# A change to a kernel

A Trainium2 kernel in Tile for eight cores. Each change is traced through the code before it is run; then its result is given, and at the end why.

## The inputs

From the reference program:

~~~python
D_MODEL = 1024
BATCH = 1
SEQ = 1024
DEPTH = 1
HEAD_DIM = 64
FOX_HEADS = 8
FOX_WIDTH = FOX_HEADS * HEAD_DIM
DIFF_HEADS = 4
DIFF_QK_DIM = 64
DIFF_V_DIM = 2 * DIFF_QK_DIM
DIFF_WIDTH = DIFF_HEADS * DIFF_V_DIM
MIX_WIDTH = FOX_WIDTH + DIFF_WIDTH
D_FF = ((8 * D_MODEL + 767) // 768) * 256
BLOCK_Q = 128
EPS = 1e-6
NEG_INF = -1e30
SPLIT_SIZES = (
    FOX_WIDTH,
    FOX_WIDTH,
    FOX_WIDTH,
    FOX_HEADS,
    2 * DIFF_HEADS * DIFF_QK_DIM,
    2 * DIFF_HEADS * DIFF_QK_DIM,
    DIFF_WIDTH,
)
IN_WIDTH = sum(SPLIT_SIZES)
MIX_WIDTH_2 = D_MODEL
POOL_WIDTH = MIX_WIDTH_2 // 2
POOL_WINDOWS = (2, 4, 8, 16)
N_POOL_GROUPS = len(POOL_WINDOWS)
POOL_GROUP = POOL_WIDTH // N_POOL_GROUPS
NA_WIDTH = MIX_WIDTH_2 - POOL_WIDTH
NA_HEAD_DIM = 64
NA_HEADS = NA_WIDTH // NA_HEAD_DIM
GRID_W = 64
WIN_ROWS = 8
WIN_COLS = 16
COL_BLOCK = 16
COL_BAND = 2 * WIN_COLS
N_COL_BLOCKS = GRID_W // COL_BLOCK
D_FF_2 = 4 * D_MODEL
IN_WIDTH_2 = POOL_WIDTH + 3 * NA_WIDTH
def setup_float32(seed=0):
    out = dict(first_inputs(seed))
    for name, value in second_inputs(seed + 1).items():
        if name != "x":
            out[name + "_2"] = value
    return out
def setup_float32(seed=0):
    import zlib
    import numpy as np
    out = dict(_drawn_inputs(seed))
    spreads = {}
    factors = {'lambda_k1': 3.017,
     'lambda_q2': 3.182,
     'diff_norm_g': 4.685,
     'ffn_norm_g': 4.048,
     'norm_mix_g_2': 4.786,
     'norm_mlp_g_2': 3.349,
     'final_g_2': 2.875}
    for name, (base, spread) in spreads.items():
        noise = np.random.default_rng([zlib.crc32(name.encode()), seed]).standard_normal(out[name].shape)
        drawn = base * np.exp(spread * noise) if base else spread * noise
        out[name] = __import__('jax').numpy.asarray(drawn.astype(out[name].dtype))
    for name, factor in factors.items():
        out[name] = (out[name] * factor).astype(out[name].dtype)
    return out
def setup_inputs():
    return {k: jnp.asarray(v).astype(jnp.bfloat16) for k, v in setup_float32(0).items()}
~~~

## The kernel

This version passes the check below. Parts that the changes do not touch are left out, as marked.

~~~python
import concourse.bass as bass
from concourse import mybir
from concourse.kernels.custom_comms.mesh import tile_mesh_allgather_device, tile_mesh_alltoall_device
F32 = mybir.dt.float32
BF = mybir.dt.bfloat16
FH = mybir.dt.float16
AF = mybir.ActivationFunctionType
ALU = mybir.AluOpType
AX = mybir.AxisListType
G = [list(range(8))]
C8 = ("core_a", "core_b", "hbm")
EPS = 1e-6
NEG = -1e30
def input_shard_spec():
    return {
        "b_forget": (None, C8),
        "w_gate": (None, None, C8),
        "w_up": (None, None, C8),
        "w_down": (None, C8, None),
        "rpb_2": (None, C8, None, None),
        "w_up_2": (None, None, C8),
        "w_down_2": (None, C8, None),
    }
def kernel(tc, ins, outs):
    nc = tc.nc
    with (
        tc.sbuf_pool(name="cst", bufs=1) as cst,
        tc.sbuf_pool(name="wts", bufs=1) as wts,
        tc.sbuf_pool(name="big", bufs=1) as big,
        tc.sbuf_pool(name="wk", bufs=3) as wk,
        tc.psum_pool(name="ps", bufs=6) as psp,
        tc.psum_pool(name="tp", bufs=2) as tpp,
        tc.tile_pool(name="dr", bufs=1, space=bass.MemoryType.DRAM) as drp,
    ):
        _body(tc, nc, ins, outs, cst, wts, big, wk, psp, tpp, drp)
def _body(tc, nc, ins, outs, cst, wts, big, wk, psp, tpp, drp):
    def after(b, a):
        tc.add_manual_dep(b.ins, a.ins.name, mybir.DependencyInfo(mybir.DependencyClass.NoSync, mybir.DependencyReason.DATA), reason="order")
        return b
    def chain(*xs_):
        for a, b in zip(xs_, xs_[1:]):
            after(b, a)
        return xs_[-1]
    class InOrder:
        def __init__(self, eng):
            self.eng, self.on, self.last = eng, True, None
        def order(self, on):
            self.on, self.last = on, None
        def __getattr__(self, name):
            f = getattr(self.eng, name)
            def g(*a, **k):
                r = f(*a, **k)
                if self.on:
                    if self.last is not None:
                        after(r, self.last)
                    self.last = r
                return r
            return g
    V, A, P, T, S = nc.vector, nc.scalar, nc.gpsimd, InOrder(nc.tensor), nc.sync
    V = InOrder(V)
    V.order(False)
    def ps():
        return psp.tile([128, 512], F32, name="ps")
    def tpb(dt=FH):
        return tpp.tile([128, 1024], dt, name="tp")
    def tpf():
        return tpp.tile([128, 512], F32, name="tp")
    late = []
    A.preload_act_table_set("natural_log_exp_and_others")
    def col(name, ap, k):
        t_ = cst.tile([128, k], BF, name=name)
        (S if late else A).dma_start(out=t_[:], in_=ap.rearrange("(k p) -> p k", p=128))
        f_ = cst.tile([128, k], F32, name=name + "f")
        late.append(lambda: P.tensor_copy(f_[:], t_[:]))
        return f_
    def bcast(name, ap, n, eng=A):
        t_ = cst.tile([128, n], BF, name=name)
        eng.dma_start(out=t_[:], in_=ap.rearrange("(o n) -> o n", o=1).broadcast_to([128, n]))
        return t_
    x_d = ins["x"][0]
    xa = wts.tile([128, 8192], BF, name="xa")
    xs = [xa[:, t * 1024:(t + 1) * 1024] for t in range(8)]
    def load_x(ts_):
        for t in ts_:
            S.dma_start(out=xs[t], in_=x_d[t * 128:(t + 1) * 128, :])
    load_x(range(4))
    zw = cst.tile([128, 512], BF, name="zw")
    V.memset(zw[:], 0.0)
    def warm(n):
        p_ = ps()
        for _ in range(n):
            T.matmul(p_[:], lhsT=zw[:, 0:128], rhs=zw[:], start=True, stop=True)
    warm(5)
    ident = cst.tile([128, 128], BF, name="ident")
    identh = cst.tile([128, 128], FH, name="identh")
    identf = cst.tile([128, 128], F32, name="identf")
    onesb = cst.tile([128, 128], BF, name="onesb")
    onesf = cst.tile([128, 128], F32, name="onesf")
    epst = cst.tile([128, 1], F32, name="epst")
    P.memset(onesb[:], 1.0)
    P.affine_select(out=ident[:], in_=onesb[:], pattern=[[1, 128]], compare_op=ALU.is_equal, fill=0.0, base=0, channel_multiplier=-1)
    P.memset(onesf[:], 1.0)
    P.memset(epst[:], EPS)
    eps2 = cst.tile([128, 1], F32, name="eps2")
    P.memset(eps2[:], EPS * EPS)
    P.affine_select(out=identf[:], in_=onesf[:], pattern=[[1, 128]], compare_op=ALU.is_equal, fill=0.0, base=0, channel_multiplier=-1)
    g_mix = col("g_mix", ins["mix_norm_g"][0], 8)
    sp = S.partition_id()
    w_in = ins["w_in"][0].rearrange("(k p) n -> p k n", p=128)
    W0 = wts.tile([128, 3072], BF, name="W0")
# ... lines 111 to 114 left out
    WF = wts.tile([128, 8, 64], BF, name="WF")
    WD = wts.tile([128, 8, 128], BF, name="WD")
    WL = wts.tile([128, 8, 1], BF, name="WL")
# ... lines 118 to 122 left out
    WA = wts.tile([128, 8, 256], FH, name="WA")
    WV = wts.tile([128, 8, 193], FH, name="WV")
# ... lines 125 to 127 left out
    mhalf = cst.tile([128, 4], F32, name="mhalf")
    P.memset(mhalf[:], -0.5)
    trif = cst.tile([128, 128], F32, name="trif")
    P.affine_select(out=trif[:], in_=onesf[:], pattern=[[1, 128]], compare_op=ALU.is_ge, fill=0.0, base=0, channel_multiplier=-1)
    cmask = cst.tile([128, 128], BF, name="cmask")
    zb = cst.tile([128, 128], BF, name="zb")
    P.memset(zb[:], 0.0)
    P.affine_select(out=cmask[:], in_=zb[:], pattern=[[-1, 128]], compare_op=ALU.is_ge, fill=NEG, base=0, channel_multiplier=1)
    tab = cst.tile([128, 8, 2], F32, name="tab")
# ... lines 137 to 140 left out
    my = cst.tile([128, 2], F32, name="my")
    P.tensor_copy(my[:], tab[:, bass.ds(pp, 1), :].rearrange("p a b -> p (a b)"))
    vp = V.partition_id()
    hT = big.tile([128, 8, 1024], BF, name="hT")
    junk = wk.tile([128, 1024], BF, name="junk", bufs=1)
    ss8 = cst.tile([128, 8], F32, name="ss8")
    r8 = cst.tile([128, 8], F32, name="r8")
    rb = big.tile([128, 1024], F32, name="rb")
    def rsq(a_, name):
        l = wk.tile([128, a_.shape[1]], F32, name=name + "l", bufs=2)
        r = wk.tile([128, a_.shape[1]], F32, name=name, bufs=2)
        A.activation(out=l[:], in_=a_, func=AF.Ln, bias=epst[:, 0:1])
        A.activation(out=r[:], in_=l[:], func=AF.Exp, scale=-0.5)
        return r
    def pow_half(a_, n, name):
        r = wk.tile([128, n], F32, name=name, bufs=4)
        P.tensor_tensor(out=r[:], in0=a_, in1=mhalf[:, 0:n], op=ALU.pow)
        return r
    dv, ac = [], []
# ... lines 160 to 172 left out
    def sq_(t):
        ac.append(A.activation(out=junk[:], in_=xs[t], func=AF.Square, scale=1.0 / 32, accum_out=ss8[:, t:t + 1]))
    def rms(hf):
        c4 = slice(hf * 4, hf * 4 + 4)
        cs = slice(hf * 512, hf * 512 + 512)
        l = wk.tile([128, 4], F32, name="l8", bufs=2)
        ac.append(A.activation(out=l[:], in_=ss8[:, c4], func=AF.Ln, bias=epst[:, 0:1]))
        ac.append(A.activation(out=r8[:, c4], in_=l[:], func=AF.Exp, scale=-0.5))
        pb = ps()
        for j in range(4):
            t = hf * 4 + j
            T.matmul(pb[:, j * 128:(j + 1) * 128], lhsT=r8[:, t:t + 1].broadcast_to([128, 128]), rhs=identf[:], start=True, stop=True)
        ac.append(A.copy(rb[:, cs], pb[:]))
    qf = big.tile([128, 1024], FH, name="qf")
    kf = big.tile([128, 1024], FH, name="kf")
    qd = big.tile([128, 1024], FH, name="qd")
    kd = big.tile([128, 1024], FH, name="kd")
    vt = big.tile([128, 8, 194], FH, name="vt")
    z = big.tile([128, 8], F32, name="z")
    Ekd = big.tile([128, 8, 8], FH, name="Ekd")
# ... lines 193 to 195 left out
    Ekf = big.tile([128, 8, 8], FH, name="Ekf")
    P.tensor_copy(Ekf[:], Ekd[:])
    Ekn = big.tile([128, 8, 8], FH, name="Ekn")
    P.tensor_copy(Ekn[:], Ekd[:])
    pos = cst.tile([128, 8, 2], F32, name="pos")
    P.iota(pos[:, :, 0], pattern=[[128, 8]], base=0, channel_multiplier=0, allow_small_or_imprecise_dtypes=True)
    P.iota(pos[:, :, 1], pattern=[[0, 8]], base=0, channel_multiplier=1, allow_small_or_imprecise_dtypes=True)
    V.tensor_scalar(Ekd[:, :, 0:2], pos[:], my[:, 0:1], 1.0 / 64, op0=ALU.mult, op1=ALU.mult)
    def k_extras(E, kT, lo):
        pt = tpb()
        for t in range(8):
            T.transpose(pt[lo:lo + 8, t * 128:(t + 1) * 128], E[:, t, :], identh[:])
        for i in range(2):
            A.copy(kT[lo:lo + 8, i * 512:i * 512 + 512], pt[lo:lo + 8, i * 512:i * 512 + 512])
    def proj_qk(hf, qk):
        cs = slice(hf * 512, hf * 512 + 512)
        for wo, (a, b), sc in (((0, (qf, qd), 0.125), (128, (kf, kd), 1.0))[qk],):
            p_ = ps()
            for k in range(8):
                T.matmul(p_[:], lhsT=WA[:, k, wo:wo + 128], rhs=hT[:, k, cs], start=(k == 0), stop=(k == 7))
        def evac():
            for o_, lo in ((b, 64), (a, 0)):
                dv.append(V.scalar_tensor_tensor(out=o_[lo:lo + 64, cs], in0=p_[lo:lo + 64, :], scalar=sc, in1=rb[lo:lo + 64, cs], op0=ALU.mult, op1=ALU.mult))
        return evac
    def proj_v(ts_):
        for t in ts_:
            p_ = ps()
            for k in range(8):
                T.matmul(p_[:, 0:193], lhsT=hT[:, k, t * 128:(t + 1) * 128], rhs=WV[:, k, :], start=(k == 0), stop=(k == 7))
            A.activation(out=vt[:, t, 1:193], in_=p_[:, 0:192], func=AF.Copy, scale=r8[:, t:t + 1])
            V.scalar_tensor_tensor(out=z[:, t:t + 1], in0=p_[:, 192:193], scalar=r8[:, t:t + 1], in1=bfg[:], op0=ALU.mult, op1=ALU.add)
# ... lines 227 to 242 left out
    dv.append(V.tensor_tensor(out=WV[:, :, 0:64], in0=WF[:], in1=g_mix[:].unsqueeze(2).broadcast_to([128, 8, 64]), op=ALU.mult))
    dv.append(V.tensor_tensor(out=WV[:, :, 192:193], in0=WL[:], in1=g_mix[:].unsqueeze(2), op=ALU.mult))
# ... lines 245 to 257 left out
    Wo = wts.tile([128, 8, 1024], BF, name="Wo")
    S.dma_start(out=Wo[:], in_=ins["w_out"][0].rearrange("(k p) n -> p k n", p=128))
    Wgu = wts.tile([128, 16 * 352], BF, name="Wgu")
# ... lines 261 to 264 left out
    FT = (128, 128, 96)
    Wd = wts.tile([128, 3, 1024], BF, name="Wd")
    for i, n in enumerate(FT):
        S.dma_start(out=Wd[0:n, i, :], in_=ins["w_down"][0][i * 128:i * 128 + n, :])
    w_in2 = ins["w_in_2"][0].rearrange("(k p) n -> p k n", p=128)
    W2 = wts.tile([128, 8, 256], BF, name="W2")
    for o, c in ((0, 512), (64, 1024), (128, 1536), (192, 0)):
        S.dma_start(out=W2[:, :, o:o + 64], in_=w_in2[:, :, bass.ds(sp * 64 + c, 64)])
    Wo2 = wts.tile([128, 8, 1024], BF, name="Wo2")
    S.dma_start(out=Wo2[:], in_=ins["w_out_2"][0].rearrange("(k p) n -> p k n", p=128))
    Wp = wts.tile([128, 4, 128], BF, name="Wp")
    S.dma_start(out=Wp[:], in_=ins["w_pool_2"][0].rearrange("g c d -> c g d"))
    Wu2 = wts.tile([128, 8, 512], BF, name="Wu2")
    S.dma_start(out=Wu2[:], in_=ins["w_up_2"][0].rearrange("(k p) n -> p k n", p=128))
    Wd2 = wts.tile([128, 4, 1024], BF, name="Wd2")
    S.dma_start(out=Wd2[:], in_=ins["w_down_2"][0].rearrange("(k p) n -> p k n", p=128))
    g_ffn = col("g_ffn", ins["ffn_norm_g"][0], 8)
    g_dif = col("g_dif", ins["diff_norm_g"][0], 1)
    g_mix2 = col("g_mix2", ins["norm_mix_g_2"][0], 8)
    g_mlp2 = col("g_mlp2", ins["norm_mlp_g_2"][0], 8)
    psc = col("psc", ins["pool_scale_2"][0], 4)
    g_fin = col("g_fin", ins["final_norm_g"], 8)
    gfin2 = bcast("gfin2", ins["final_g_2"], 1024, S)
    gd8 = cst.tile([128, 1], F32, name="gd8")
    ggm = cst.tile([128, 8], F32, name="ggm")
    late.append(lambda: P.tensor_tensor(out=ggm[:], in0=g_fin[:], in1=g_mix2[:], op=ALU.mult))
    gsq = cst.tile([128, 8, 128], BF, name="gsq")
    gs8 = cst.tile([128, 8], F32, name="gs8")
    late.append(lambda: P.tensor_tensor(out=gs8[:], in0=g_fin[:], in1=g_fin[:], op=ALU.mult))
    late.append(lambda: P.tensor_scalar(gs8[:], gs8[:], EPS, None, op0=ALU.add))
    late.append(lambda: P.tensor_copy(gsq[:], gs8[:].unsqueeze(2).broadcast_to([128, 8, 128])))
    late.append(lambda: P.tensor_scalar(gd8[:], g_dif[:], 0.8, None, op0=ALU.mult))
    e12 = cst.tile([128, 2], F32, name="e12")
    for i in range(2):
        V.scalar_tensor_tensor(out=junk[:, 0:64], in0=lams[2 * i][:], scalar=1.0, in1=lams[2 * i + 1][:], op0=ALU.mult, op1=ALU.mult, accum_out=e12[:, i:i + 1])
    A.activation(out=e12[:], in_=e12[:], func=AF.Exp)
    nlam = cst.tile([128, 1], F32, name="nlam")
    V.tensor_tensor(out=nlam[:], in0=e12[:, 1:2], in1=e12[:, 0:1], op=ALU.subtract)
    V.tensor_scalar(nlam[:], nlam[:], -0.2, None, op0=ALU.add)
    def decay():
        az = wk.tile([128, 8], F32, name="az")
        V.scalar_tensor_tensor(out=az[:], in0=z[:], scalar=-1.0, in1=z[:], op0=ALU.mult, op1=ALU.max)
        A.activation(out=az[:], in_=az[:], func=AF.Exp, scale=-1.0)
        A.activation(out=az[:], in_=az[:], func=AF.Ln, bias=1.0)
        lf = wk.tile([128, 8], F32, name="lf")
        V.scalar_tensor_tensor(out=lf[:], in0=z[:], scalar=0.0, in1=az[:], op0=ALU.min, op1=ALU.subtract)
        inc = wk.tile([128, 8], F32, name="inc")
        V.tensor_tensor_scan(out=inc[:], data0=onesf[:, 0:8], data1=lf[:], initial=0.0, op0=ALU.mult, op1=ALU.add)
        V.tensor_tensor(out=inc[:], in0=inc[:], in1=lf[:], op=ALU.subtract)
        dec.append((lf, inc))
    def decay2():
        lf, inc = dec[0]
        pc = tpf()
        T.matmul(pc[:, 0:8], lhsT=trif[:], rhs=lf[:], start=True, stop=False)
        T.matmul(pc[:, 0:8], lhsT=onesf[:], rhs=inc[:], start=False, stop=True)
        r1 = wk.tile([128, 8], F32, name="r1", bufs=1)
        A.activation(out=r1[:], in_=pc[:, 0:8], func=AF.Copy, scale=-1.0 / 64)
        P.tensor_copy(Ekf[:, :, 0], r1[:])
        P.tensor_tensor(out=r1[:], in0=r1[:], in1=Ekf[:, :, 0], op=ALU.subtract)
        P.tensor_copy(Ekf[:, :, 1], r1[:])
        P.tensor_tensor(out=r1[:], in0=r1[:], in1=Ekf[:, :, 1], op=ALU.subtract)
        P.tensor_copy(Ekf[:, :, 2], r1[:])
    dec = []
    class Unit:
        def __init__(self, t, kts, qT, kT, rows, lo, Eq, bias_qk, bias_kq, vap, dv, lcol, out_ap):
            self.__dict__.update(locals())
            self.qs = slice(t * 128, (t + 1) * 128)
            self.ch = [kts[i:i + 4] for i in range(0, len(kts), 4)]
        def scores(self):
            nm = wk.tile([128, 1], F32, name="nm", bufs=4)
            mx = wk.tile([128, 2], F32, name="mx", bufs=4) if len(self.ch) > 1 else None
            for ci, c in enumerate(self.ch):
                p_ = ps()
                w = len(c) * 128
                b = self.bias_qk(c)
                T.matmul(p_[:, 0:w], lhsT=self.qT[self.rows, self.qs], rhs=self.kT[self.rows, c[0] * 128:c[0] * 128 + w], start=True, stop=(b is None))
                if b is not None:
                    off, bap, wid = b
                    T.matmul(p_[:, off:off + wid], lhsT=ident[:], rhs=bap, start=False, stop=True)
                if mx is None:
                    V.tensor_reduce(out=nm[:], in_=p_[:, 0:w], axis=AX.X, op=ALU.max, negate=True)
                else:
                    V.tensor_reduce(out=mx[:, ci:ci + 1], in_=p_[:, 0:w], axis=AX.X, op=ALU.max)
            if mx is not None:
                V.tensor_reduce(out=nm[:], in_=mx[:], axis=AX.X, op=ALU.max, negate=True)
            E = self.Eq[:, self.t, :]
            P.tensor_copy(E[:, 3:4], nm[:])
            self.anchor = P.tensor_tensor(out=E[:, 4:5], in0=nm[:], in1=E[:, 3:4], op=ALU.subtract).ins
        def maxima(self):
            lo = self.lo
            pt = tpb(BF)
            T.transpose(pt[lo:lo + 8, 0:128], self.Eq[:, self.t, :], ident[:])
            self.i_max = V.tensor_scalar(self.qT[lo:lo + 8, self.qs], pt[lo:lo + 8, 0:128], 1.0 / 64, None, op0=ALU.mult).ins
        def probs(self):
            self.PT = wk.tile([128, 1024], FH, name="PT", bufs=3)
            for ci, c in enumerate(self.ch):
                p_ = ps()
                for j, kt in enumerate(c):
                    b = self.bias_kq(kt)
                    o_ = p_[:, j * 128:(j + 1) * 128]
                    T.matmul(o_, lhsT=self.kT[self.rows, kt * 128:(kt + 1) * 128], rhs=self.qT[self.rows, self.qs], start=True, stop=(b is None))
                    if b is not None:
                        T.matmul(o_, lhsT=b, rhs=ident[:], start=False, stop=True)
                w = len(c) * 128
                self.i_exp = A.activation(out=self.PT[:, ci * 512:ci * 512 + w], in_=p_[:, 0:w], func=AF.Exp).ins
        def values(self):
            po = tpf()
            n = len(self.kts)
            dv = self.dv
            for i, kt in enumerate(self.kts):
                T.matmul(po[:, 0:dv + 1], lhsT=self.PT[:, i * 128:(i + 1) * 128], rhs=self.vap(kt), start=(i == 0), stop=(i == n - 1))
            rl = wk.tile([128, 1], F32, name="rl", bufs=4)
            V.reciprocal(rl[:], po[:, self.lcol:self.lcol + 1])
            o0 = 1 if self.lcol == 0 else 0
            A.activation(out=self.out_ap, in_=po[:, o0:o0 + dv], func=AF.Copy, scale=rl[:, 0:1])
    def attend(units, hooks, mid, dummies):
        n = len(units)
        for i in range(n + 5):
            for f in hooks.get(i, ()):
                f()
            if i < n:
                units[i].scores()
            if 0 <= i - 2 < n:
                units[i - 2].maxima()
            for f in mid.get(i, ()):
                f()
            if i in dummies:
                warm(dummies[i])
            if 0 <= i - 3 < n:
                units[i - 3].probs()
            if 0 <= i - 4 < n:
                units[i - 4].values()
    def new_Eq(name):
        Eq = big.tile([128, 8, 8], BF, name=name)
        P.memset(Eq[:], 0.0)
        P.memset(Eq[:, :, 0:3], 4096.0)
        return Eq
    def causal_qk(t):
        return lambda c: ((t - c[0]) * 128, cmask[:], 128) if c[-1] == t else None
    def causal_kq(t):
        return lambda kt: cmask[:] if kt == t else None
    def tables():
        zf = cst.tile([64, 19 * 96], BF, name="zf")
        P.memset(zf[:], 0.0)
        Qd = drp.tile([64 * 19 * 96], BF, name="Qd")
        qt = Qd[:]
        S.dma_start(out=qt.rearrange("(q f) -> q f", q=64), in_=zf[:])
        rp = ins["rpb_2"][0][0]
        S.dma_start(
            out=bass.AP(tensor=qt.tensor, offset=qt.offset + 2 * 96 + 1, ap=[[19 * 96 + 1, 64], [96, 15], [1, 31]]),
            in_=rp.unsqueeze(0).broadcast_to([64, 15, 31]),
        )
        TB = cst.tile([128, 18, 64], BF, name="TB")
        q3 = qt.rearrange("(q s f) -> q s f", q=64, f=96)
        for i in range(2):
            S.dma_start(out=TB[i * 64:(i + 1) * 64, :, :], in_=q3[:, 1 - i:19 - i, 16:80])
        c0 = cst.tile([128, 1], F32, name="c0")
        for i in range(2):
            P.iota(c0[i * 64:(i + 1) * 64, :], pattern=[[0, 1]], base=-8, channel_multiplier=1, allow_small_or_imprecise_dtypes=True)
        P.tensor_scalar(c0[:], c0[:], 0.0, 48.0, op0=ALU.max, op1=ALU.min)
        kc = cst.tile([128, 64], F32, name="kc")
        P.iota(kc[:], pattern=[[1, 64]], base=0, channel_multiplier=0, allow_small_or_imprecise_dtypes=True)
        P.tensor_scalar(kc[:], kc[:], c0[:, 0:1], None, op0=ALU.subtract)
        ok = cst.tile([128, 64], F32, name="ok")
        P.tensor_scalar(ok[:], kc[:], 0.0, None, op0=ALU.is_ge)
        P.tensor_scalar(kc[:], kc[:], 15.0, None, op0=ALU.is_le)
        P.tensor_tensor(out=ok[:], in0=ok[:], in1=kc[:], op=ALU.mult)
        ng = cst.tile([128, 64], F32, name="ng")
        P.tensor_scalar(ng[:], ok[:], 1.0, -NEG, op0=ALU.subtract, op1=ALU.mult)
        P.tensor_tensor(out=TB[:], in0=TB[:], in1=ok[:].unsqueeze(1).broadcast_to([128, 18, 64]), op=ALU.mult)
        P.tensor_tensor(out=TB[:], in0=TB[:], in1=ng[:].unsqueeze(1).broadcast_to([128, 18, 64]), op=ALU.add)
        rm = cst.tile([128, 18], F32, name="rm")
        P.memset(rm[:], NEG)
        for i in range(2):
            P.memset(rm[i * 64:(i + 1) * 64, 4 + i:12 + i], 0.0)
        TI = cst.tile([128, 18, 64], BF, name="TI")
        P.tensor_tensor(out=TI[:], in0=TB[:], in1=rm[:].unsqueeze(2).broadcast_to([128, 18, 64]), op=ALU.add)
        dd = cst.tile([128, 3, 128], F32, name="dd")
        P.iota(dd[:], pattern=[[128, 3], [-1, 128]], base=-128, channel_multiplier=1, allow_small_or_imprecise_dtypes=True)
        nh_ = cst.tile([128, 2], F32, name="nh_")
        P.tensor_scalar(nh_[:, 0:1], my[:, 1:2], -1.0, None, op0=ALU.mult)
        b1 = cst.tile([128, 3, 128], F32, name="b1")
        P.tensor_scalar(b1[:], dd[:], nh_[:, 0:1], None, op0=ALU.is_ge)
        P.tensor_scalar(dd[:], dd[:], my[:, 1:2], None, op0=ALU.is_lt)
        BM = cst.tile([128, 3, 128], BF, name="BM")
        P.tensor_tensor(out=BM[:], in0=b1[:], in1=dd[:], op=ALU.mult)
        tk = cst.tile([128, 8], F32, name="tk")
        P.iota(tk[:], pattern=[[128, 8]], base=0, channel_multiplier=1, allow_small_or_imprecise_dtypes=True)
        th = cst.tile([128, 8], F32, name="th")
        P.tensor_scalar(th[:], tk[:], my[:, 1:2], 1024.0, op0=ALU.add, op1=ALU.min)
        P.tensor_scalar(tk[:], tk[:], my[:, 1:2], 0.0, op0=ALU.subtract, op1=ALU.max)
        rc = cst.tile([128, 8], F32, name="rc")
        V.tensor_tensor(out=rc[:], in0=th[:], in1=tk[:], op=ALU.subtract)
        V.reciprocal(rc[:], rc[:])
        qn = big.tile([128, 1024], FH, name="qn")
        kn = big.tile([128, 1024], FH, name="kn")
        P.memset(qn[64:72, :], 64.0)
        vu = big.tile([128, 8, 129], FH, name="vu")
        P.memset(vu[:, :, 0:1], 1.0)
        Eqn = new_Eq("Eqn")
        return zf, TB, TI, BM, rc, qn, kn, vu, Eqn
    sD = big.tile([128, 8, 128], FH, name="sD")
    sF = big.tile([128, 8, 64], FH, name="sF")
    Eqd, Eqf = new_Eq("Eqd"), new_Eq("Eqf")
    rD = big.tile([128, 8, 128], FH, name="rD")
    rF = big.tile([128, 8, 64], FH, name="rF")
    units = [Unit(t, list(range(t + 1)), qd, kd, slice(0, 128), 0, Eqd, causal_qk(t), causal_kq(t), lambda kt: vt[:, kt, 65:194], 128, 128, sD[:, t, :]) for t in range(8)]
    units += [Unit(t, list(range(t + 1)), qf, kf, slice(0, 72), 64, Eqf, causal_qk(t), causal_kq(t), lambda kt: vt[:, kt, 0:65], 64, 0, sF[:, t, :]) for t in range(8)]
    df = big.tile([128, 4, 128], F32, name="df")
    dn = big.tile([128, 4, 128], FH, name="dn")
    mT = big.tile([128, 8, 128], FH, name="mT")
    x1T = rb[:].rearrange("p (k j) -> p k j", k=8)
    x2 = big.tile([128, 1024], F32, name="x2")
    x2T = x2[:].rearrange("p (k j) -> p k j", k=8)
    y = big.tile([128, 1024], F32, name="y")
    yT = y[:].rearrange("p (k j) -> p k j", k=8)
    own = big.tile([128, 4, 256], FH, name="own")
    on1 = cst.tile([128, 128], BF, name="on1")
    late.append(lambda: P.memset(on1[:], 1.0))
    def heads_T(r_, k0):
        pt = tpb()
        f_ = r_.rearrange("p a b -> p (a b)")
        for i in range(4):
            T.transpose(pt[:, i * 128:(i + 1) * 128], f_[:, i * 128:(i + 1) * 128], identh[:])
        o_ = mT[:, k0:k0 + 4, :].rearrange("p a b -> p (a b)")
        A.copy(o_[:, 0:256], pt[:, 0:256])
        V.tensor_copy(o_[:, 256:512], pt[:, 256:512])
    def out_proj(W, ks, base, out, tail=None):
        pp_ = [ps(), ps()]
        for hh in range(2):
            for f in range(4):
                ft = hh * 4 + f
                for i, k in enumerate(ks):
                    T.matmul(pp_[hh][:, f * 128:(f + 1) * 128], lhsT=W[:, k, ft * 128:(ft + 1) * 128], rhs=mT[:, k, :], start=(i == 0), stop=(i == 3))
        for f0, nf in ((0, 4), (4, 2), (6, 2)):
            o = (f0 % 4) * 128
            V.tensor_tensor(out=out[:, f0:f0 + nf, :], in0=pp_[f0 // 4][:, o:o + nf * 128].rearrange("p (a b) -> p a b", b=128), in1=base(f0, nf), op=ALU.add)
            if tail is not None:
                tail(f0, nf)
    def sq_sum(xT, accs):
        def go(f0, nf):
            sq = wk.tile([128, 512], BF, name="sq", bufs=2)
            A.activation(out=sq[:, 0:nf * 128], in_=xT[:, f0:f0 + nf, :].rearrange("p a b -> p (a b)"), func=AF.Square)
            for w, acc in accs:
                for f in range(nf):
                    T.matmul(acc[:, 0:128], lhsT=w(f0 + f), rhs=sq[:, f * 128:(f + 1) * 128], start=(f0 + f == 0), stop=(f0 + f == 7))
        return go
    def rs_b(acc, bias, name):
        l = wk.tile([128, 128], F32, name="rsl", bufs=1)
        r = wk.tile([128, 128], F32, name=name, bufs=1)
        A.activation(out=l[:], in_=acc, func=AF.Ln, scale=1.0 / 1024, bias=bias)
        A.activation(out=r[:], in_=l[:], func=AF.Exp, scale=-0.5)
        return r
    def gather(xT, r, g, parts):
        warm(8)
        for k in range(8):
            V.scalar_tensor_tensor(out=own[:, k // 2, (k % 2) * 128:(k % 2) * 128 + 128], in0=xT[:, k, :], scalar=g[:, k:k + 1], in1=r[:], op0=ALU.mult, op1=ALU.mult)
        with tc.collective(replica_groups=G, shared_outs=list(parts), sems=4) as cc:
            for i in range(4):
                inc = cc.remote_dma_broadcast_einops(parts[i], own[:, i, :], remote_sem=cc.sems[i], repeat="R p f -> S p R f")
            for i in range(4):
                cc.wait_inc(cc.sems[i], inc, acquire=[parts[i]])
    def diff_a():
        rD4 = rD[:].rearrange("p (h c) d -> p h c d", c=2)
        P.tensor_scalar(df[:], rD4[:, :, 1, :], nlam[:, 0:1], None, op0=ALU.mult)
        P.tensor_tensor(out=df[:], in0=df[:], in1=rD4[:, :, 0, :], op=ALU.add)
    def diff_s():
        ss4 = wk.tile([128, 4], F32, name="ss4", bufs=1)
        for h in range(4):
            V.scalar_tensor_tensor(out=junk[:, 0:128], in0=df[:, h, :], scalar=1.0 / 128, in1=df[:, h, :], op0=ALU.mult, op1=ALU.mult, accum_out=ss4[:, h:h + 1])
        dec.append(rsq(ss4[:], "r4"))
    def diff_n():
        r4 = dec[-1]
        V.tensor_tensor(out=dn[:], in0=df[:], in1=r4[:].unsqueeze(2).broadcast_to([128, 4, 128]), op=ALU.mult)
    def diff_t():
        pt = tpb()
        for i in range(4):
            T.transpose(pt[:, i * 128:(i + 1) * 128], dn[:, i, :], identh[:])
        V.tensor_scalar(mT[:, 4:8, :].rearrange("p a b -> p (a b)"), pt[:, 0:512], gd8[:, 0:1], None, op0=ALU.mult)
    def diff_b():
        out_proj(Wo, (4, 5, 6, 7), lambda f, n: hT[:, f:f + n, bass.ds(vp * 128, 128)], x2T)
    def lates():
        with tc.issue_after(units[4].anchor):
            for f in late:
                f()
    attend(units, {
        0: [lambda: proj_v(range(3))],
        1: [lambda: proj_v(range(3, 6))],
        2: [lambda: proj_v((6, 7))],
        3: [decay],
        5: [decay2, lates],
        7: [lambda: k_extras(Ekf, kf, 64)],
        12: [lambda: tile_mesh_alltoall_device(tc, rD[:], sD[:], replica_groups=G)],
        14: [diff_a],
        17: [lambda: V.order(True)],
    }, {17: [diff_s], 18: [diff_n], 19: [diff_t]}, {i: 1 + (i > 15) for i in range(10, 20)})
    tile_mesh_alltoall_device(tc, rF[:], sF[:], replica_groups=G)
    diff_b()
    heads_T(rF[:], 0)
    acc = tpf()
    out_proj(Wo, (0, 1, 2, 3), lambda f, n: x2T[:, f:f + n, :], x1T, sq_sum(x1T, [(lambda f: on1[:], acc)]))
    hTf = hT[:].rearrange("p a b -> p (a b)")
    ag = [hTf.bitcast(FH)[:, i * 2048:(i + 1) * 2048].rearrange("p (a b) -> p a b", a=8) for i in range(4)]
    r = rs_b(acc[:, 0:128], epst[:, 0:1], "rT")
    tc.keep_in_program_order(A.preload_act_table_set("silu_and_others"))
    gather(x1T, r, g_ffn, ag)
    V.order(False)
    dum = cst.tile([128, 1], F32, name="dum")
    anchor = P.tensor_copy(dum[:], own[:, 3, 255:256]).ins
    def sumsq(x_, s_):
        A.activation(out=junk[:, 0:x_.shape[1]], in_=x_, func=AF.Square, scale=1.0 / 32, accum_out=s_)
    def plus(s_, n, name):
        a_ = wk.tile([128, 1], F32, name=name, bufs=4)
        V.tensor_reduce(out=a_[:], in_=s_, axis=AX.X, op=ALU.add)
        return a_
    def hrhs(parts, k, hf):
        return parts[k // 2][:, hf * 4:hf * 4 + 4, (k % 2) * 128:(k % 2) * 128 + 128]
    def htok(parts, k, t):
        return parts[k // 2][:, t, (k % 2) * 128:(k % 2) * 128 + 128]
    aT = W0[:, 0:3072].bitcast(FH).rearrange("p (i n) -> p i n", i=3)
    for hf in range(2):
        cs = slice(hf * 512, hf * 512 + 512)
        acc = []
        for i, n in enumerate(FT):
            acc.append((i, n, Wg, ps()))
            acc.append((i, n, Wu, ps()))
        for kk in range(4) if hf == 0 else range(1):
            for i, n, W, p_ in acc:
                for k in range(kk * 2, kk * 2 + 2) if hf == 0 else range(8):
                    T.matmul(p_[0:n, :], lhsT=W[:, k, i * 128:i * 128 + n], rhs=hrhs(ag, k, hf), start=(k == 0), stop=(k == 7))
        for i, n in enumerate(FT):
            sg = wk.tile([128, 512], FH, name="sg")
            A.activation(out=sg[0:n, :], in_=acc[2 * i][3][0:n, :], func=AF.Silu)
            V.tensor_tensor(out=aT[0:n, i, cs], in0=acc[2 * i + 1][3][0:n, :], in1=sg[0:n, :], op=ALU.mult)
    CH = ((0, 512), (512, 384), (896, 128))
    def chunks(ap):
        return [ap[:, 8 * o:8 * (o + n)].rearrange("p (a b) -> p a b", a=8) for o, n in CH]
    CHF = ((0, 4), (4, 3), (7, 1))
    def down_T(sends, recvs, go):
        with tc.collective(replica_groups=G, shared_outs=list(recvs), sems=3) as cc:
            for c, (f0, nf) in enumerate(CHF):
                for hf in range(2):
                    for f in range(nf):
# ... lines 608 to 614 left out
        def sums(c):
            n_ = CHF[c][1] * 128
            p_ = ps()
            for r_ in range(8):
                T.matmul(p_[:, 0:n_], lhsT=identh[:], rhs=recvs[c][:, r_, :], start=(r_ == 0), stop=(r_ == 7))
            return p_
        def adds(c, p_):
            f0, nf = CHF[c]
            V.tensor_tensor(out=x2T[:, f0:f0 + nf, :], in0=p_[:, 0:nf * 128].rearrange("p (a b) -> p a b", b=128), in1=x1T[:, f0:f0 + nf, :], op=ALU.add)
            go(f0, nf)
# ... lines 625 to 629 left out
        adds(2, p2)
    def down_reduce(aT_, W, kts, sends, recvs, idt, resid, x_out, s_, gb, xg, sg_):
        with tc.collective(replica_groups=G, shared_outs=list(recvs), sems=3) as cc:
            for c, (o, n_) in enumerate(CH):
                for t in range(8):
                    p_ = ps()
                    for i, n in enumerate(kts):
                        T.matmul(p_[:, 0:n_], lhsT=aT_[0:n, i, t * 128:(t + 1) * 128], rhs=W[0:n, i, o:o + n_], start=(i == 0), stop=(i == len(kts) - 1))
                    (V.tensor_copy if t % 2 else A.copy)(sends[c][:, t, :], p_[:, 0:n_])
                inc = cc.remote_dma_broadcast_einops(recvs[c], sends[c], remote_sem=cc.sems[c], rearrange="R p S f -> S p R f")
            for c in range(3):
                cc.wait_inc(cc.sems[c], inc, acquire=[recvs[c]])
        for c, (o, n_) in enumerate(CH):
            cs = slice(o, o + n_)
            p_ = ps()
            for r_ in range(8):
                T.matmul(p_[:, 0:n_], lhsT=idt[:], rhs=recvs[c][:, r_, :], start=(r_ == 0), stop=(r_ == 7))
            V.tensor_tensor(out=x_out[:, cs], in0=p_[:, 0:n_], in1=resid[:, cs], op=ALU.add)
            sumsq(x_out[:, cs], s_[:, c:c + 1])
            V.tensor_tensor(out=xg[:, cs], in0=x_out[:, cs], in1=gb[:, cs], op=ALU.mult)
# ... lines 650 to 653 left out
    rcv_h = chunks(xa[:].bitcast(FH))
    a1, ag1 = tpf(), tpf()
    down_T(snd_h, rcv_h, sq_sum(x2T, [(lambda f: gsq[:, f, :], ag1), (lambda f: on1[:], a1)]))
    r12 = rs_b(ag1[:, 0:128], eps2[:, 0:1], "rT")
    gather(x2T, r12, ggm, ag)
    r1 = rs_b(a1[:, 0:128], epst[:, 0:1], "r1T")
    for k in range(8):
        V.scalar_tensor_tensor(out=yT[:, k, :], in0=x2T[:, k, :], scalar=g_fin[:, k:k + 1], in1=r1[:], op0=ALU.mult, op1=ALU.mult)
    with tc.issue_after(anchor):
        zf, TB, TI, BM, rc, qn, kn, vu, Eqn = tables()
    k_extras(Ekn, kn, 64)
    def vu_out(t, p_):
        (V.tensor_copy if t % 2 else A.copy)(vu[:, t, 1:129], p_[:, 0:128])
    pq = [ps(), ps()]
    pv = [ps() for _ in range(4)]
    for i in range(4):
        for hf in range(2):
            for k in (2 * i, 2 * i + 1):
                T.matmul(pq[hf][:], lhsT=W2[:, k, 0:128], rhs=hrhs(ag, k, hf), start=(k == 0), stop=(k == 7))
        for t in range(4):
            for k in (2 * i, 2 * i + 1):
                T.matmul(pv[t][:, 0:128], lhsT=htok(ag, k, t), rhs=W2[:, k, 128:256], start=(k == 0), stop=(k == 7))
    for hf in range(2):
        cs = slice(hf * 512, hf * 512 + 512)
        V.tensor_scalar(qn[0:64, cs], pq[hf][0:64, :], 0.125, None, op0=ALU.mult)
        A.copy(kn[0:64, cs], pq[hf][64:128, :])
    for t in range(4):
        vu_out(t, pv[t])
    def vu_late():
        for t in range(4, 8):
            p_ = ps()
            for k in range(8):
                T.matmul(p_[:, 0:128], lhsT=htok(ag, k, t), rhs=W2[:, k, 128:256], start=(k == 0), stop=(k == 7))
            vu_out(t, p_)
    sP = big.tile([128, 8, 64], FH, name="sP")
    def pooling(ts_):
        for t in ts_:
            p_ = tpf()
            js = [j for j in (-1, 0, 1) if 0 <= t + j < 8]
            for i, j in enumerate(js):
                T.matmul(p_[:, 0:64], lhsT=BM[:, j + 1, :], rhs=vu[:, t + j, 65:129], start=(i == 0), stop=(i == len(js) - 1))
            V.scalar_tensor_tensor(out=sP[:, t, :], in0=p_[:, 0:64], scalar=rc[:, t:t + 1], in1=vu[:, t, 65:129], op0=ALU.mult, op1=ALU.subtract)
    rP = big.tile([128, 8, 64], FH, name="rP")
    def pool_a():
        pt = tpb()
        rP2 = rP[:].rearrange("p a b -> p (a b)")
        for i in range(4):
            T.transpose(pt[:, i * 128:(i + 1) * 128], rP2[:, i * 128:(i + 1) * 128], identh[:])
        A.copy(pT[:].rearrange("p a b -> p (a b)"), pt[:, 0:512])
    def pool_b():
        p_ = ps()
        for i in range(4):
            T.matmul(p_[:, i * 128:(i + 1) * 128], lhsT=Wp[:, i, :], rhs=pT[:, i, :], start=True, stop=True)
        V.tensor_tensor(out=mT[:, 0:4, :], in0=p_[:].rearrange("p (a b) -> p a b", a=4), in1=psc[:].unsqueeze(2).broadcast_to([128, 4, 128]), op=ALU.mult)
    def pool_c():
        out_proj(Wo2, (0, 1, 2, 3), lambda f, n: yT[:, f:f + n, :], yT)
    pT = big.tile([128, 4, 128], FH, name="pT")
    sN = big.tile([128, 8, 64], FH, name="sN")
    nu = []
    KT = [(0, 4), (0, 4), (0, 5), (1, 6), (2, 7), (3, 8), (4, 8), (4, 8)]
    for t in range(8):
        tb = (TI if 2 <= t <= 5 else TB)[:].rearrange("p s f -> p (s f)")
        def bqk(c, t=t, tb=tb):
            s0 = (2 * (c[0] - t) + 8) * 64
            return 0, tb[:, s0:s0 + 128 * len(c)], 128 * len(c)
        def bkq(kt, t=t, tb=tb):
            s0 = (2 * (kt - t) + 8) * 64
            return tb[:, s0:s0 + 128]
        nu.append(Unit(t, list(range(*KT[t])), qn, kn, slice(0, 72), 64, Eqn, bqk, bkq, lambda kt: vu[:, kt, 0:65], 64, 0, sN[:, t, :]))
    attend(nu, {
        1: [vu_late],
        2: [lambda: pooling(range(4))],
        3: [lambda: pooling(range(4, 8))],
        4: [lambda: tile_mesh_alltoall_device(tc, rP[:], sP[:], replica_groups=G)],
        9: [lambda: V.order(True), pool_a],
    }, {10: [pool_b]}, {0: 3, 1: 2, 2: 2, 3: 2, 4: 2, 8: 1, 9: 1, 10: 2, 11: 2})
    rN = big.tile([128, 8, 64], FH, name="rN")
    tile_mesh_alltoall_device(tc, rN[:], sN[:], replica_groups=G)
    pool_c()
    heads_T(rN[:], 4)
    acc = tpf()
    x3T = x1T
    out_proj(Wo2, (4, 5, 6, 7), lambda f, n: yT[:, f:f + n, :], x3T, sq_sum(x3T, [(lambda f: on1[:], acc)]))
    r = rs_b(acc[:, 0:128], epst[:, 0:1], "rT")
    gather(x3T, r, g_mlp2, ag)
    V.order(False)
    aT2 = Wgu[:, 0:4096].rearrange("p (i n) -> p i n", i=4)
    for hf in range(2):
        cs = slice(hf * 512, hf * 512 + 512)
        acc = [ps() for _ in range(4)]
        for kk in range(4) if hf == 0 else range(1):
            for i in range(4):
                for k in range(kk * 2, kk * 2 + 2) if hf == 0 else range(8):
                    T.matmul(acc[i][:], lhsT=Wu2[:, k, i * 128:(i + 1) * 128], rhs=hrhs(ag, k, hf), start=(k == 0), stop=(k == 7))
        for i in range(4):
            rl = wk.tile([128, 512], BF, name="sg")
            A.activation(out=rl[:], in_=acc[i][:], func=AF.Relu)
            V.tensor_tensor(out=aT2[:, i, cs], in0=acc[i][:], in1=rl[:], op=ALU.mult)
    for hh in range(2):
        pt = tpf()
        for f in range(4):
            T.transpose(pt[:, f * 128:(f + 1) * 128], x3T[:, hh * 4 + f, :], identf[:])
        A.copy(x2[:, hh * 512:hh * 512 + 512], pt[:])
    x3, x4 = x2, rb
    snd_b = chunks(Wo[:].rearrange("p a b -> p (a b)"))
    rcv_b = chunks(xa[:])
    s3 = wk.tile([128, 3], F32, name="s3", bufs=4)
    down_reduce(aT2, Wd2, (128,) * 4, snd_b, rcv_b, ident, x3, x4, s3, gfin2, y, None)
    r = rsq(plus(s3[:], 3, "a1")[:], "rn")
    of = big.tile([128, 4, 256], BF, name="of")
# ... lines 764 to 779 left out
~~~

## The check

Each version is built for the chip and then run in the instruction-level simulator with its race detector on. The run must end, and the outputs must be finite and agree with the reference within bounds. A version can fail by a data race, a semaphore race, a deadlock, NaN or inf, wrong values, a read of memory that it has not written, or a refusal by the build. The simulator fills memory that was never written with NaN and refuses most reads of bytes that still belong to an earlier tile. Tile gives a tile its slot at its first write; tiles of one tag take their slots in the order in which the code first writes them, while other ready work may be reordered; a deadlock over slots is found when the kernel is built. The race detector takes semaphore waits and drains, with what follows from them, as order. Queue order serves between TensorE's matmuls and transposes, except in the row-tile case below; on another engine it does not order a compute instruction's write after an earlier compute instruction's read, whatever the distance. It also counts as data races, when nothing orders them, two engines on one PSUM bank and 32-partition quadrant, reads included; two matmuls from different row tiles of one tiling mode into one bank and quadrant; and two Pool instructions in which different Q7 cores both read or both write the same 16 partitions, the cores being counted from each operand's start partition. A wait on an engine's compute instruction covers its earlier compute instructions. Most reads of SBUF or PSUM bytes last written under another tensor's name are refused, padding included.

## Change 1, to the kernel above

~~~diff
--- before.py
+++ after.py
@@ -65,13 +65,13 @@
         return tpp.tile([128, 1024], dt, name="tp")
     def tpf():
         return tpp.tile([128, 512], F32, name="tp")
-    late = []
+    late, later = [], []
     A.preload_act_table_set("natural_log_exp_and_others")
     def col(name, ap, k):
         t_ = cst.tile([128, k], BF, name=name)
         (S if late else A).dma_start(out=t_[:], in_=ap.rearrange("(k p) -> p k", p=128))
         f_ = cst.tile([128, k], F32, name=name + "f")
-        late.append(lambda: P.tensor_copy(f_[:], t_[:]))
+        (late if name in ("g_mix", "g_ffn", "g_dif") else later).append(lambda: P.tensor_copy(f_[:], t_[:]))
         return f_
     def bcast(name, ap, n, eng=A):
         t_ = cst.tile([128, n], BF, name=name)
@@ -287,12 +287,12 @@
     gfin2 = bcast("gfin2", ins["final_g_2"], 1024, S)
     gd8 = cst.tile([128, 1], F32, name="gd8")
     ggm = cst.tile([128, 8], F32, name="ggm")
-    late.append(lambda: P.tensor_tensor(out=ggm[:], in0=g_fin[:], in1=g_mix2[:], op=ALU.mult))
+    later.append(lambda: P.tensor_tensor(out=ggm[:], in0=g_fin[:], in1=g_mix2[:], op=ALU.mult))
     gsq = cst.tile([128, 8, 128], BF, name="gsq")
     gs8 = cst.tile([128, 8], F32, name="gs8")
-    late.append(lambda: P.tensor_tensor(out=gs8[:], in0=g_fin[:], in1=g_fin[:], op=ALU.mult))
-    late.append(lambda: P.tensor_scalar(gs8[:], gs8[:], EPS, None, op0=ALU.add))
-    late.append(lambda: P.tensor_copy(gsq[:], gs8[:].unsqueeze(2).broadcast_to([128, 8, 128])))
+    later.append(lambda: P.tensor_tensor(out=gs8[:], in0=g_fin[:], in1=g_fin[:], op=ALU.mult))
+    later.append(lambda: P.tensor_scalar(gs8[:], gs8[:], EPS, None, op0=ALU.add))
+    later.append(lambda: P.tensor_copy(gsq[:], gs8[:].unsqueeze(2).broadcast_to([128, 8, 128])))
     late.append(lambda: P.tensor_scalar(gd8[:], g_dif[:], 0.8, None, op0=ALU.mult))
     e12 = cst.tile([128, 2], F32, name="e12")
     for i in range(2):
@@ -326,17 +326,24 @@
         P.tensor_copy(Ekf[:, :, 2], r1[:])
     dec = []
     class Unit:
-        def __init__(self, t, kts, qT, kT, rows, lo, Eq, bias_qk, bias_kq, vap, dv, lcol, out_ap):
+        def __init__(self, t, kts, qT, kT, rows, lo, Eq, bias_qk, bias_kq, vap, dv, lcol, out_ap, add_max=False):
             self.__dict__.update(locals())
             self.qs = slice(t * 128, (t + 1) * 128)
             self.ch = [kts[i:i + 4] for i in range(0, len(kts), 4)]
         def scores(self):
             nm = wk.tile([128, 1], F32, name="nm", bufs=4)
             mx = wk.tile([128, 2], F32, name="mx", bufs=4) if len(self.ch) > 1 else None
+            mx2 = wk.tile([128, 2], F32, name="mx2", bufs=4) if self.add_max else None
             for ci, c in enumerate(self.ch):
                 p_ = ps()
                 w = len(c) * 128
                 b = self.bias_qk(c)
+                if self.add_max:
+                    T.matmul(p_[:, 0:w], lhsT=self.qT[self.rows, self.qs], rhs=self.kT[self.rows, c[0] * 128:c[0] * 128 + w], start=True, stop=True)
+                    V.tensor_tensor_reduce(
+                        out=junk[:, 0:w], in0=p_[:, 0:w], in1=b[1], scale=1.0, scalar=(-3.0e38 if ci == 0 else mx2[:, ci - 1:ci]),
+                        op0=ALU.add, op1=ALU.max, accum_out=mx2[:, ci:ci + 1])
+                    continue
                 T.matmul(p_[:, 0:w], lhsT=self.qT[self.rows, self.qs], rhs=self.kT[self.rows, c[0] * 128:c[0] * 128 + w], start=True, stop=(b is None))
                 if b is not None:
                     off, bap, wid = b
@@ -345,6 +352,12 @@
                     V.tensor_reduce(out=nm[:], in_=p_[:, 0:w], axis=AX.X, op=ALU.max, negate=True)
                 else:
                     V.tensor_reduce(out=mx[:, ci:ci + 1], in_=p_[:, 0:w], axis=AX.X, op=ALU.max)
+            if self.add_max:
+                E = self.Eq[:, self.t, :]
+                n = len(self.ch) - 1
+                P.tensor_copy(E[:, 5:6], mx2[:, n:n + 1])
+                P.tensor_tensor(out=E[:, 6:7], in0=mx2[:, n:n + 1], in1=E[:, 5:6], op=ALU.subtract)
+                return
             if mx is not None:
                 V.tensor_reduce(out=nm[:], in_=mx[:], axis=AX.X, op=ALU.max, negate=True)
             E = self.Eq[:, self.t, :]
@@ -448,21 +461,24 @@
         P.tensor_scalar(dd[:], dd[:], my[:, 1:2], None, op0=ALU.is_lt)
         BM = cst.tile([128, 3, 128], BF, name="BM")
         P.tensor_tensor(out=BM[:], in0=b1[:], in1=dd[:], op=ALU.mult)
-        tk = cst.tile([128, 8], F32, name="tk")
-        P.iota(tk[:], pattern=[[128, 8]], base=0, channel_multiplier=1, allow_small_or_imprecise_dtypes=True)
-        th = cst.tile([128, 8], F32, name="th")
-        P.tensor_scalar(th[:], tk[:], my[:, 1:2], 1024.0, op0=ALU.add, op1=ALU.min)
-        P.tensor_scalar(tk[:], tk[:], my[:, 1:2], 0.0, op0=ALU.subtract, op1=ALU.max)
-        rc = cst.tile([128, 8], F32, name="rc")
-        V.tensor_tensor(out=rc[:], in0=th[:], in1=tk[:], op=ALU.subtract)
-        V.reciprocal(rc[:], rc[:])
+        TF = cst.tile([128, 3, 128], F32, name="TF")
+        for v, b_ in enumerate((512, 0, 896)):
+            P.iota(TF[:, v, :], pattern=[[1, 128]], base=b_, channel_multiplier=0, allow_small_or_imprecise_dtypes=True)
+        P.tensor_scalar(b1[:], TF[:], my[:, 1:2], 1024.0, op0=ALU.add, op1=ALU.min)
+        P.tensor_scalar(TF[:], TF[:], my[:, 1:2], 0.0, op0=ALU.subtract, op1=ALU.max)
+        V.tensor_tensor(out=TF[:], in0=b1[:], in1=TF[:], op=ALU.subtract)
+        V.reciprocal(TF[:], TF[:])
+        SB = cst.tile([128, 3, 3, 128], FH, name="SB")
+        for v in range(3):
+            P.tensor_tensor(out=SB[:, v, :, :], in0=BM[:], in1=TF[:, v, :].unsqueeze(1).broadcast_to([128, 3, 128]), op=ALU.mult)
+            P.tensor_tensor(out=SB[:, v, 1, :], in0=SB[:, v, 1, :], in1=ident[:], op=ALU.subtract)
         qn = big.tile([128, 1024], FH, name="qn")
         kn = big.tile([128, 1024], FH, name="kn")
         P.memset(qn[64:72, :], 64.0)
         vu = big.tile([128, 8, 129], FH, name="vu")
         P.memset(vu[:, :, 0:1], 1.0)
         Eqn = new_Eq("Eqn")
-        return zf, TB, TI, BM, rc, qn, kn, vu, Eqn
+        return zf, TB, TI, SB, qn, kn, vu, Eqn
     sD = big.tile([128, 8, 128], FH, name="sD")
     sF = big.tile([128, 8, 64], FH, name="sF")
     Eqd, Eqf = new_Eq("Eqd"), new_Eq("Eqf")
@@ -555,7 +571,7 @@
         5: [decay2, lates],
         7: [lambda: k_extras(Ekf, kf, 64)],
         12: [lambda: tile_mesh_alltoall_device(tc, rD[:], sD[:], replica_groups=G)],
-        14: [diff_a],
+        13: [diff_a],
         17: [lambda: V.order(True)],
     }, {17: [diff_s], 18: [diff_n], 19: [diff_t]}, {i: 1 + (i > 15) for i in range(10, 20)})
     tile_mesh_alltoall_device(tc, rF[:], sF[:], replica_groups=G)
@@ -571,6 +587,9 @@
     V.order(False)
     dum = cst.tile([128, 1], F32, name="dum")
     anchor = P.tensor_copy(dum[:], own[:, 3, 255:256]).ins
+    with tc.issue_after(anchor):
+        for f in later:
+            f()
     def sumsq(x_, s_):
         A.activation(out=junk[:, 0:x_.shape[1]], in_=x_, func=AF.Square, scale=1.0 / 32, accum_out=s_)
     def plus(s_, n, name):
@@ -660,40 +679,33 @@
     for k in range(8):
         V.scalar_tensor_tensor(out=yT[:, k, :], in0=x2T[:, k, :], scalar=g_fin[:, k:k + 1], in1=r1[:], op0=ALU.mult, op1=ALU.mult)
     with tc.issue_after(anchor):
-        zf, TB, TI, BM, rc, qn, kn, vu, Eqn = tables()
+        zf, TB, TI, SB, qn, kn, vu, Eqn = tables()
     k_extras(Ekn, kn, 64)
-    def vu_out(t, p_):
-        (V.tensor_copy if t % 2 else A.copy)(vu[:, t, 1:129], p_[:, 0:128])
     pq = [ps(), ps()]
-    pv = [ps() for _ in range(4)]
+    pv = [ps(), ps()]
     for i in range(4):
         for hf in range(2):
             for k in (2 * i, 2 * i + 1):
                 T.matmul(pq[hf][:], lhsT=W2[:, k, 0:128], rhs=hrhs(ag, k, hf), start=(k == 0), stop=(k == 7))
-        for t in range(4):
+        for t in range(8):
             for k in (2 * i, 2 * i + 1):
-                T.matmul(pv[t][:, 0:128], lhsT=htok(ag, k, t), rhs=W2[:, k, 128:256], start=(k == 0), stop=(k == 7))
+                T.matmul(pv[t // 4][:, (t % 4) * 128:(t % 4) * 128 + 128], lhsT=htok(ag, k, t), rhs=W2[:, k, 128:256], start=(k == 0 and t % 4 == 0), stop=(k == 7 and t % 4 == 3))
     for hf in range(2):
         cs = slice(hf * 512, hf * 512 + 512)
         V.tensor_scalar(qn[0:64, cs], pq[hf][0:64, :], 0.125, None, op0=ALU.mult)
         A.copy(kn[0:64, cs], pq[hf][64:128, :])
-    for t in range(4):
-        vu_out(t, pv[t])
-    def vu_late():
-        for t in range(4, 8):
-            p_ = ps()
-            for k in range(8):
-                T.matmul(p_[:, 0:128], lhsT=htok(ag, k, t), rhs=W2[:, k, 128:256], start=(k == 0), stop=(k == 7))
-            vu_out(t, p_)
-    sP = big.tile([128, 8, 64], FH, name="sP")
-    def pooling(ts_):
-        for t in ts_:
-            p_ = tpf()
+    V.tensor_copy(vu[:, 0:4, 1:129], pv[0][:].rearrange("p (a b) -> p a b", a=4))
+    A.copy(vu[:, 4:8, 1:129], pv[1][:].rearrange("p (a b) -> p a b", a=4))
+    sP = sD[:].rearrange("p a b -> p (a b)")[:, 0:512].rearrange("p (a b) -> p a b", a=8)
+    def pooling(h):
+        p_ = ps()
+        for t in range(4 * h, 4 * h + 4):
             js = [j for j in (-1, 0, 1) if 0 <= t + j < 8]
+            v = 1 if t == 0 else 2 if t == 7 else 0
             for i, j in enumerate(js):
-                T.matmul(p_[:, 0:64], lhsT=BM[:, j + 1, :], rhs=vu[:, t + j, 65:129], start=(i == 0), stop=(i == len(js) - 1))
-            V.scalar_tensor_tensor(out=sP[:, t, :], in0=p_[:, 0:64], scalar=rc[:, t:t + 1], in1=vu[:, t, 65:129], op0=ALU.mult, op1=ALU.subtract)
-    rP = big.tile([128, 8, 64], FH, name="rP")
+                T.matmul(p_[:, (t % 4) * 64:(t % 4) * 64 + 64], lhsT=SB[:, v, j + 1, :], rhs=vu[:, t + j, 65:129], start=(i == 0), stop=(i == len(js) - 1))
+        A.copy(sP[:, 4 * h:4 * h + 4, :], p_[:, 0:256].rearrange("p (a b) -> p a b", a=4))
+    rP = rD[:].rearrange("p a b -> p (a b)")[:, 0:512].rearrange("p (a b) -> p a b", a=8)
     def pool_a():
         pt = tpb()
         rP2 = rP[:].rearrange("p a b -> p (a b)")
@@ -708,7 +720,7 @@
     def pool_c():
         out_proj(Wo2, (0, 1, 2, 3), lambda f, n: yT[:, f:f + n, :], yT)
     pT = big.tile([128, 4, 128], FH, name="pT")
-    sN = big.tile([128, 8, 64], FH, name="sN")
+    sN = sF[:]
     nu = []
     KT = [(0, 4), (0, 4), (0, 5), (1, 6), (2, 7), (3, 8), (4, 8), (4, 8)]
     for t in range(8):
@@ -719,15 +731,14 @@
         def bkq(kt, t=t, tb=tb):
             s0 = (2 * (kt - t) + 8) * 64
             return tb[:, s0:s0 + 128]
-        nu.append(Unit(t, list(range(*KT[t])), qn, kn, slice(0, 72), 64, Eqn, bqk, bkq, lambda kt: vu[:, kt, 0:65], 64, 0, sN[:, t, :]))
+        nu.append(Unit(t, list(range(*KT[t])), qn, kn, slice(0, 72), 64, Eqn, bqk, bkq, lambda kt: vu[:, kt, 0:65], 64, 0, sN[:, t, :], True))
     attend(nu, {
-        1: [vu_late],
-        2: [lambda: pooling(range(4))],
-        3: [lambda: pooling(range(4, 8))],
+        2: [lambda: pooling(0)],
+        3: [lambda: pooling(1)],
         4: [lambda: tile_mesh_alltoall_device(tc, rP[:], sP[:], replica_groups=G)],
         9: [lambda: V.order(True), pool_a],
     }, {10: [pool_b]}, {0: 3, 1: 2, 2: 2, 3: 2, 4: 2, 8: 1, 9: 1, 10: 2, 11: 2})
-    rN = big.tile([128, 8, 64], FH, name="rN")
+    rN = rF[:]
     tile_mesh_alltoall_device(tc, rN[:], sN[:], replica_groups=G)
     pool_c()
     heads_T(rN[:], 4)
~~~

### Trace

1. The diff, hunk by hunk.
   - `late, later = [], []`; `col` sends every cast except g_mix, g_ffn and g_dif to `later`.
   - The ggm, gs8 and gsq lambdas move to `later`; gd8 stays in `late`.
   - `Unit` gains `add_max`: tag mx2 ([128,2] F32, 4 bufs), a `tensor_tensor_reduce` writing junk and mx2, and Eq columns 5 and 6 in place of 3 and 4.
   - `tables`: tk, th and rc go; TF [128,3,128] F32 and SB [128,3,3,128] FH come; b1 is rewritten.
   - diff_a moves from hook 14 to 13.
   - The `later` loop runs after `anchor`.
   - pv becomes two ps banks of four 128-column groups; vu is copied out by two instructions; vu_late goes.
   - pooling takes one ps bank per half instead of a tp slot per tile. sP, rP, sN and rN become views of sD, rD, sF and rF.

2. Is everything in `later` written before its first read? Its order is g_mix2, g_mlp2, psc, g_fin, then ggm, gs8 twice, gsq. So g_fin and g_mix2 are cast before ggm reads them, and gs8 is complete before gsq. The loop stands right after `anchor`, following the first gather. The first readers are gsq in `down_T(snd_h, rcv_h, sq_sum(x2T, [(lambda f: gsq[:, f, :], ag1)...`, then ggm, g_fin, psc and g_mlp2, all further down. g_ffn, g_dif, gd8 and on1 stay in `late`, run at hook 5 before their readers. `(S if late else A)` sees the same first append, g_mix. Where g_mix is cast early is in left-out lines, and its place as first element of `late` is unchanged.

3. Scores under `add_max`. For t=0, KT is (0,4): one chunk, w=512, `b` = (0, tb[:,512:1024], 512). For t=2, KT is (0,5): chunk [0..3] gives s0=256, w=512; chunk [4] gives s0=12*64=768, w=128, ending at 896. For t=7, KT is (4,8): s0=128, ending at 640. The row is 18*64=1152, so all slices are inside and equal in width to `p_[:, 0:w]`. Every unit in `nu` has a bias, so `b[1]` is never taken from None.

4. Operands of the reduce: in0 is PSUM F32, in1 is SBUF BF, the output is junk (1024 wide, BF), and the scalar is an immediate or [128,1] SBUF. That is one PSUM tensor input, within the Trainium skill's PSUM page limit of at most one for VectorE. in1 and the pointer scalar start at partition 0. For chunk 1 the scalar `mx2[:, 0:1]` was written by chunk 0's accumulator on the same engine; Tile tracks that access and supplies the semaphore. The result is max(previous, chunk maximum), left in column n = len(ch)-1, which is the column Pool reads: 0 for t=0, 1 for t=2. The mask is at most about -2e30, above -3e38 and finite in BF, and junk is not read back from here.

5. The maximum is now positive and sits in columns 5 and 6. Does the key side negate it? Ekd's constants are in lines 193 to 195, left out. The printed lines constrain them: `P.memset(qn[64:72, :], 64.0)` makes all eight extra rows 64 during scores, and `maxima` later replaces them by Eq/64. In the base version rows 3 and 4 carry nm/64, so they need key entries 64 to subtract the maximum. Those entries add 2*64*64=8192 to each score in the first pass. With nothing cancelling, nm would contain -8192 and the second pass would give exp(-8192)=0, then a reciprocal of 0. The base passes, so columns 5 to 7 must sum to -128.

6. The natural arrangement, -64 in columns 5 and 6, makes max/64*(-64) = -max, split into a BF part and its remainder as before. Columns 3 and 4 of Eqn stay 0 from `new_Eq`, so the old subtraction vanishes. A split such as -128 in one column would break this, but two entries of 64 mirrored by two of -64 is the arrangement the new pair of columns addresses. This remains an inference from partly unseen lines.

7. Unused `nm` and `mx` tiles: the path returns before any write, and a slot is given at first write, so neither holds one. `self.anchor` is missing on `nu` units; the only use is `units[4].anchor`, an older unit without `add_max`.

8. Pooling weights. Output token q is the free index of lhsT, so the count must run along the free axis: `pattern=[[1, 128]], base=b_`. v=0 uses base 512, where half-windows up to 8 do not clip, right for t=1..6 (128 to 895). v=1 uses 0 for t=0; v=2 uses 896 for t=7. SB = BM/count, and its j=0 block has `ident` subtracted, giving average minus value, equal to the old `rc` multiply and subtract. b1 is rewritten only after BM has read it, both tracked. TF is handed Pool to V to Pool by dependencies. Each operand starts at partition 0, so Pool cores keep their own 16 partitions. Growth is 1536+2304+128 bytes; the tiles removed free 4096+96, so space does not tighten.

9. pv bits. Bank pv[0]: i=0, t=0, k=0 starts and clears the bank's bits in all four quadrants (M=128). t=1, k=0 has start False on clear bits, so it overwrites and sets; k=1 accumulates. In the middle, i=2 adds k=4,5 for each t. Last, t=3, k=7 has stop. One start per bank, on the first matmul issued there, over disjoint columns, is the idiom the PSUM page gives; T is chained in order, so t=0 does come first. pv[1] starts likewise at t=4.

10. Pooling bank: t=1's start clears bits after t=0's group is finished, leaving t=0's data intact. t=0 has js (0,1), t=7 has (-1,0); 64-column slots end at 256, which A.copy reads. vu tiles 0..7 are now all written before `attend`, so t=3 may read tile 4. The two vu copies read different banks.

11. Slots: pq and pv take 4 of 6 ps where 6 were taken; pooling needs one ps at a time, released by A. T's wait there is on SB and vu, whose producers precede it in program order and depend on no later T instruction. No cycle appears.

12. Reused buffers. sP covers the first 512 of 1024 FH of sD; its write must follow the first exchange's read of sD, a tracked access to the same tile. Could a peer write rD while diff_a reads it? The write is remote, in the second exchange. The printed collectives reuse destinations in the same way: `gather(..., ag)` lands three times in one hT region with reads between, declared by `shared_outs`, and peers wait for ready signals. The inside of `tile_mesh_alltoall_device` is not printed. rF's reads in `heads_T(rF[:], 0)` and rN's are likewise under one name, so no foreign-name read arises.

13. diff_a at 13 follows the exchange traced at 12. sD's last tile is written by `values` of unit 7 at i=11, so sends are not behind diff_a's Pool wait. The cost is only an earlier stall.

14. Weighing: no printed line yields a certain fault. The riskiest new dependence is the key constant facing columns 5 and 6, closed by the cancellation that the 64.0 memset forces; the next is reuse of rD across cores, closed by the collective's ready signals on the named tile. If wrong, the first would give inf or NaN. The forecast is a pass.

Verdict before the run: it passes the check (chance of passing: 80 in 100).

### Result

The version passed the check.

## Why change 1 passed

A near version read memory that it had not written, or went out of bounds:

~~~text
concourse.bass_interp.WorkerFailure: Worker process crashed during simulation: 1 (exit code 1), 2 (exit code 1), 3 (exit code 1), 4 (exit code 1), 5 (exit code 1), 6 (exit code 1), 7 (exit code 1), 8 (exit code 1)
Worker 1 raised RuntimeError: Attempt to read data for sbuf tensor gsq_459 (id: 74) accessed memory that's uninitialized
(The other workers' errors are in this exception's `raised`, and on stderr.)
~~~

From that version to this one:

~~~diff
--- before.py
+++ after.py
@@ -588,4 +588,7 @@
     dum = cst.tile([128, 1], F32, name="dum")
     anchor = P.tensor_copy(dum[:], own[:, 3, 255:256]).ins
+    with tc.issue_after(anchor):
+        for f in later:
+            f()
     def sumsq(x_, s_):
         A.activation(out=junk[:, 0:x_.shape[1]], in_=x_, func=AF.Square, scale=1.0 / 32, accum_out=s_)
@@ -677,6 +680,4 @@
         V.scalar_tensor_tensor(out=yT[:, k, :], in0=x2T[:, k, :], scalar=g_fin[:, k:k + 1], in1=r1[:], op0=ALU.mult, op1=ALU.mult)
     with tc.issue_after(anchor):
-        for f in later:
-            f()
         zf, TB, TI, SB, qn, kn, vu, Eqn = tables()
     k_extras(Ekn, kn, 64)
@@ -689,5 +690,5 @@
         for t in range(8):
             for k in (2 * i, 2 * i + 1):
-                T.matmul(pv[t // 4][:, (t % 4) * 128:(t % 4) * 128 + 128], lhsT=htok(ag, k, t), rhs=W2[:, k, 128:256], start=(k == 0 and t % 4 == 0), stop=(k == 7))
+                T.matmul(pv[t // 4][:, (t % 4) * 128:(t % 4) * 128 + 128], lhsT=htok(ag, k, t), rhs=W2[:, k, 128:256], start=(k == 0 and t % 4 == 0), stop=(k == 7 and t % 4 == 3))
     for hf in range(2):
         cs = slice(hf * 512, hf * 512 + 512)
~~~

The change could most easily have broken where the casts of the second half's gains were put off into `later`. Tile derives a dependence from the order in which the code issues accesses, so the write of `gsq` must stand in the code before the matmuls that read it. In this version `for f in later: f()` follows `anchor = P.tensor_copy(dum[:], own[:, 3, 255:256]).ins`, ahead of `down_T(snd_h, rcv_h, sq_sum(x2T, [(lambda f: gsq[:, f, :], ag1)...`, of `gather(x2T, r12, ggm, ag)` and of the reads of `g_fin`.

The near version ran the same loop beside `tables()`, after all of these. Its message, "Attempt to read data for sbuf tensor gsq_459 ... uninitialized", names the tensor that the first of those readers takes. The rule comes from the message and the code's order.

That version also had `stop=(k == 7)` in the value projection. The PSUM page gives `last_mm` no effect on the hardware, and the message concerns SBUF, so that line does not explain it.

The negated maximum holds if the unseen constants of `Ekd` are -64 in columns 5 and 6. The packed `pv` banks lose no partial sum, because only `k == 0 and t % 4 == 0` starts each one.

The trace in hindsight. Step 2 decided it: it placed the loop before `down_T`, and its list of readers includes the three that the near version starved, those of `gsq`, `ggm` and `g_fin`. No step's finding is shown false. In step 5, "columns 5 to 7 must sum to -128" takes the entries of 64 in columns 3 and 4 from what those columns are for, since no printed line shows them. It rightly leaves out columns 0 to 2: `new_Eq` sets them to 4096, so their query rows are 64 in both passes and their share cancels.

Steps 5 and 6 rested on left-out lines, step 12 on the unprinted inside of the exchange. The result settles for the simulator the sign of columns 5 and 6, the reuse of `rD` and `rF`, and the legality of `tensor_tensor_reduce` with these operands.

To carry over. When initialising work is deferred into a list of lambdas under Tile, find the place where the list is run and check that every reader of its outputs is issued later in the code.
